# A change to a kernel

A Trainium2 kernel in Tile for eight cores. Each change is traced through the code before it is run; then its result is given, and at the end why.

## The reference

~~~python
import jax, jax.numpy as jnp
from jax import lax
import numpy as np
D_MODEL = 1024
BATCH = 1
SEQ = 2048
DEPTH = 1
CHUNK = 64
Q_BLOCK = 128
EPS = 1e-6
SB_HEADS = 8
SB_HEAD_DIM = 64
SB_WIDTH = SB_HEADS * SB_HEAD_DIM
MLA_HEADS = 8
MLA_NOPE_DIM = 64
MLA_ROPE_DIM = 32
MLA_V_DIM = 64
MLA_Q_LORA = 384
MLA_KV_LORA = 256
MLA_QK_DIM = MLA_NOPE_DIM + MLA_ROPE_DIM
MLA_WIDTH = MLA_HEADS * MLA_V_DIM
ROPE_THETA = 10000.0
N_BRANCH = 2
IN_SPLIT_SIZES = (SB_WIDTH, SB_WIDTH, SB_WIDTH, SB_WIDTH,
                  MLA_Q_LORA, MLA_KV_LORA, MLA_ROPE_DIM, MLA_WIDTH,
                  N_BRANCH * D_MODEL)
IN_COLS = sum(IN_SPLIT_SIZES)
kernel_name = "hybrid_stickbreaking_mla_gated_block"
def rmsnorm(x, g):
    x32 = x.astype(jnp.float32)
    inv = lax.rsqrt(jnp.mean(x32 * x32, axis=-1, keepdims=True) + EPS)
    return (x32 * inv).astype(x.dtype) * g
def rope_tables(seq_len):
    half = MLA_ROPE_DIM // 2
    inv_freq = ROPE_THETA ** (-jnp.arange(half, dtype=jnp.float32) / half)
    ang = jnp.arange(seq_len, dtype=jnp.float32)[:, None] * inv_freq[None, :]
    return jnp.cos(ang), jnp.sin(ang)
def apply_rope(x, cos, sin):
    half = x.shape[-1] // 2
    x32 = x.astype(jnp.float32)
    x1, x2 = x32[..., :half], x32[..., half:]
    c, s = cos[None, :, None, :], sin[None, :, None, :]
    return jnp.concatenate([x1 * c - x2 * s, x1 * s + x2 * c], axis=-1).astype(x.dtype)
def to_query_blocks(q):
    b, s, h, d = q.shape
    return q.reshape(b, s // Q_BLOCK, Q_BLOCK, h, d).transpose(1, 0, 3, 2, 4)
def from_query_blocks(o):
    nb, b, h, qb, d = o.shape
    return o.transpose(1, 0, 3, 2, 4).reshape(b, nb * qb, h, d)
def stick_breaking_attention(q, k, v):
    seq_len = q.shape[1]
    scale = q.shape[-1] ** -0.5
    key_pos = jnp.arange(seq_len)
    qb = to_query_blocks(q)
    def block(args):
        q_blk, i = args
        q_pos = i * Q_BLOCK + jnp.arange(Q_BLOCK)
        z = jnp.einsum("bhqd,bshd->bhqs", q_blk, k).astype(jnp.float32) * scale
        strict = key_pos[None, :] < q_pos[:, None]
        log_beta = jax.nn.log_sigmoid(z)
        log_1m = jnp.where(strict, jax.nn.log_sigmoid(-z), 0.0)
        later = lax.cumsum(log_1m, axis=3, reverse=True) - log_1m
        w = jnp.where(strict, jnp.exp(log_beta + later), 0.0)
        return jnp.einsum("bhqs,bshd->bhqd", w.astype(v.dtype), v)
    o = lax.map(block, (qb, jnp.arange(qb.shape[0])))
    return from_query_blocks(o)
def chunk_causal_softmax_attention(q, k, v):
    seq_len = q.shape[1]
    scale = q.shape[-1] ** -0.5
    key_chunk = jnp.arange(seq_len) // CHUNK
    qb = to_query_blocks(q)
    def block(args):
        q_blk, i = args
        q_chunk = (i * Q_BLOCK + jnp.arange(Q_BLOCK)) // CHUNK
        allowed = key_chunk[None, :] <= q_chunk[:, None]
        z = jnp.einsum("bhqd,bshd->bhqs", q_blk, k).astype(jnp.float32) * scale
        p = jax.nn.softmax(jnp.where(allowed, z, -jnp.inf), axis=-1)
        return jnp.einsum("bhqs,bshd->bhqd", p.astype(v.dtype), v)
    o = lax.map(block, (qb, jnp.arange(qb.shape[0])))
    return from_query_blocks(o)
def setup_float32(seed: int = 0) -> dict:
    key = jax.random.key(0)
    ks = jax.random.split(key, 16)
    f32 = jnp.float32
    def nrm(k, shape, fan_in):
        return jax.random.normal(k, shape, f32) * (fan_in ** -0.5)
    def gain(k, n):
        return 1.0 + 0.01 * jax.random.normal(k, (DEPTH, n), f32)
    return {
        "x": jax.random.normal(ks[0], (BATCH, SEQ, D_MODEL), f32),
        "norm_in_g": gain(ks[1], D_MODEL),
        "w_in": nrm(ks[2], (DEPTH, D_MODEL, IN_COLS), D_MODEL),
        "b_gate": 0.1 * jax.random.normal(ks[3], (DEPTH, N_BRANCH * D_MODEL), f32),
        "q_norm_g": gain(ks[4], MLA_Q_LORA),
        "w_q_up": nrm(ks[5], (DEPTH, MLA_Q_LORA, MLA_HEADS * MLA_QK_DIM), MLA_Q_LORA),
        "kv_norm_g": gain(ks[6], MLA_KV_LORA),
        "w_kv_up": nrm(ks[7], (DEPTH, MLA_KV_LORA, MLA_HEADS * (MLA_NOPE_DIM + MLA_V_DIM)), MLA_KV_LORA),
        "w_o_sb": nrm(ks[8], (DEPTH, SB_WIDTH, D_MODEL), SB_WIDTH),
        "w_o_mla": nrm(ks[9], (DEPTH, MLA_WIDTH, D_MODEL), MLA_WIDTH),
        "w_out": nrm(ks[10], (DEPTH, D_MODEL, D_MODEL), D_MODEL),
        "norm_f_g": 1.0 + 0.01 * jax.random.normal(ks[11], (D_MODEL,), f32),
    }
def reference_float32(x, norm_in_g, w_in, b_gate, q_norm_g, w_q_up, kv_norm_g, w_kv_up,
              w_o_sb, w_o_mla, w_out, norm_f_g):
    b, s, _ = x.shape
    cos, sin = rope_tables(s)
    offsets = [int(o) for o in np.cumsum(IN_SPLIT_SIZES)[:-1]]
    for l in range(DEPTH):
        h = rmsnorm(x, norm_in_g[l])
        proj = jnp.einsum("bsd,de->bse", h, w_in[l])
        (q_sb, k_sb, v_sb, gate_sb, c_q, c_kv, k_rope,
         gate_mla, gate_logits) = jnp.split(proj, offsets, axis=-1)
        o_sb = stick_breaking_attention(
            q_sb.reshape(b, s, SB_HEADS, SB_HEAD_DIM),
            k_sb.reshape(b, s, SB_HEADS, SB_HEAD_DIM),
            v_sb.reshape(b, s, SB_HEADS, SB_HEAD_DIM)).reshape(b, s, SB_WIDTH)
        y_sb = jnp.einsum("bsc,cd->bsd", o_sb * jax.nn.silu(gate_sb), w_o_sb[l])
        q = jnp.einsum("bsr,re->bse", rmsnorm(c_q, q_norm_g[l]), w_q_up[l])
        q = q.reshape(b, s, MLA_HEADS, MLA_QK_DIM)
        q_nope, q_rope = q[..., :MLA_NOPE_DIM], q[..., MLA_NOPE_DIM:]
        q_rope = apply_rope(q_rope, cos, sin)
        kv = jnp.einsum("bsr,re->bse", rmsnorm(c_kv, kv_norm_g[l]), w_kv_up[l])
        kv = kv.reshape(b, s, MLA_HEADS, MLA_NOPE_DIM + MLA_V_DIM)
        k_nope, v_mla = kv[..., :MLA_NOPE_DIM], kv[..., MLA_NOPE_DIM:]
        k_rope = apply_rope(k_rope[:, :, None, :], cos, sin)
        q_full = jnp.concatenate([q_nope, q_rope], axis=-1)
        k_full = jnp.concatenate(
            [k_nope, jnp.broadcast_to(k_rope, (b, s, MLA_HEADS, MLA_ROPE_DIM))], axis=-1)
        o_mla = chunk_causal_softmax_attention(q_full, k_full, v_mla).reshape(b, s, MLA_WIDTH)
        y_mla = jnp.einsum("bsc,cd->bsd", o_mla * jax.nn.silu(gate_mla), w_o_mla[l])
        g = jax.nn.sigmoid(gate_logits + b_gate[l]).reshape(b, s, N_BRANCH, D_MODEL)
        merged = g[:, :, 0, :] * y_sb + g[:, :, 1, :] * y_mla
        x = x + jnp.einsum("bsd,de->bse", merged, w_out[l])
    return rmsnorm(x, norm_f_g)
_drawn_inputs = setup_float32
def setup_float32(seed=0):
    import zlib
    import numpy as np
    out = dict(_drawn_inputs(seed))
    spreads = {}
    factors = {'norm_in_g': 8.0, 'b_gate': 7.292, 'q_norm_g': 8.0, 'kv_norm_g': 8.0, 'norm_f_g': 5.653}
    for name, (base, spread) in spreads.items():
        noise = np.random.default_rng([zlib.crc32(name.encode()), seed]).standard_normal(out[name].shape)
        drawn = base * np.exp(spread * noise) if base else spread * noise
        out[name] = __import__('jax').numpy.asarray(drawn.astype(out[name].dtype))
    for name, factor in factors.items():
        out[name] = (out[name] * factor).astype(out[name].dtype)
    return out
def setup_inputs():
    return {k: jnp.asarray(v).astype(jnp.bfloat16) for k, v in setup_float32(0).items()}
def reference(**inputs):
    out = reference_float32(**{k: v.astype(jnp.float32) for k, v in inputs.items()})
    return jax.tree.map(lambda v: v.astype(jnp.bfloat16), out)
~~~

## The kernel

This version passes the check below.

~~~python
import numpy as np
import ml_dtypes
import concourse.bass as bass
from concourse import mybir
F32 = mybir.dt.float32
BF = mybir.dt.bfloat16
HF = mybir.dt.float16
ALU = mybir.AluOpType
AF = mybir.ActivationFunctionType
AX = mybir.AxisListType
GROUPS = [list(range(8))]
EPS = 1e-6
NEG = -1.0e30
def input_shard_spec():
    return {}
def _rope_table():
    half = 16
    inv = (10000.0 ** (-np.arange(half, dtype=np.float32) / half)).astype(np.float32)
    out = np.zeros((8, 128, 2, 256), np.float32)
    for r in range(8):
        pos = np.concatenate([Q * 512 + r * 64 + np.arange(64) for Q in range(4)]).astype(np.float32)
        ang = inv[:, None] * pos[None, :]
        c, s = np.cos(ang), np.sin(ang)
        for hh in range(4):
            b = hh * 32
            out[r, b:b + 16, 0] = c
            out[r, b + 16:b + 32, 0] = c
            out[r, b:b + 16, 1] = -s
            out[r, b + 16:b + 32, 1] = s
    return out
def _consts():
    c = np.zeros((128, 1344), np.float32)
    c[:, 0:128] = np.eye(128)
    a = np.arange(128)[:, None]
    b = np.arange(128)[None, :]
    c[:, 128:256] = NEG
    key = a // 64 * 64 + (a - 1) % 64
    c[:, 256:384] = np.where(key < b, 0.0, NEG)
    c[0:64, 384:448] = NEG
    c[64:128, 448:512] = NEG
    c[:, 512:640] = np.where(key >= b, 1.0, 0.0)
    c[:, 640:768] = 1.0
    c[:, 960:1088] = np.eye(128, k=1) - np.eye(128)
    c[127, 1088] = 1.0
    c[127, 1216:1344] = 1.0
    c[:, 768:896] = NEG
    c[64:128, 896:960] = NEG
    return c.astype(ml_dtypes.bfloat16)
def kernel(tc, ins, outs):
    nc = tc.nc
    out = outs[0]
    x = ins["x"]
    w_in = ins["w_in"]
    pid = nc.sync.partition_id()
    ET = mybir.EngineType
    class Door:
        def __init__(self, outs_, sems, stream=None):
            self.outs, self.n, self.stream, self.cc = outs_, sems, stream, None
        def send(self, o, i, gather=False):
            if self.cc is None:
                with tc.collective(replica_groups=GROUPS, shared_outs=self.outs, sems=self.n, stream=self.stream) as self.cc:
                    self.sems = list(self.cc.sems)
                    self.go(o, i, gather)
            else:
                self.go(o, i, gather)
        def go(self, o, i, gather):
            s = self.sems.pop(0)
            if gather:
                n = self.cc.remote_dma_broadcast_einops(o, i, remote_sem=s, repeat="R p f -> S p R f")
            else:
                n = self.cc.remote_dma_broadcast_einops(o, i, remote_sem=s, rearrange="R p S f -> S p R f")
            self.cc.wait_inc(s, n, acquire=[o])
    def a2a(*pairs):
        door = Door([o for o, _ in pairs], len(pairs))
        for o, i in pairs:
            door.send(o, i)
    def after(ins_, dep):
        tc.add_manual_dep(ins_.ins, dep.ins.name, mybir.DependencyInfo(mybir.DependencyClass.Sync, mybir.DependencyReason.DATA), reason="queue order of the loads")
    P = tc.sbuf_pool(name="pers", bufs=1)
    man = tc.manual_schedule(engines={ET.PE, ET.Activation, ET.DVE, ET.SP, ET.Pool})
    with P as P, man:
        guard = [tc.psum_pool(name="ps", bufs=1)]
        ps = guard[0].__enter__()
        bank = [ps]
        def zt(name="z", dtype=F32):
            k = len(bank)
            return bank[-1].tile([128, (1024, 512, 512)[k - 1] * (4 // mybir.dt.size(dtype))], dtype, name=name, tag="zkb"[k - 1], bufs=(3, 8, 6)[k - 1])
        def banks(name):
            guard.pop().__exit__(None, None, None)
            guard.append(tc.psum_pool(name=name, bufs=1, reuse_waits="tile"))
            bank.append(guard[0].__enter__())
        def split(z, a):
            return z[:].rearrange("p (a b) -> p a b", a=a)
        cst = P.tile([128, 1344], BF, name="cst")
        ident = cst[:, 0:128]
        tri1 = cst[:, 256:384]
        tri2 = cst[:, 128:384]
        mask_m1 = cst[:, 384:448]
        mask_m2 = cst[:, 448:512]
        upto = cst[:, 512:640]
        allk = cst[:, 640:768]
        shd = cst[:, 960:1088]
        sh0 = cst[:, 1088:1216]
        last = cst[:, 1216:1344]
        identh = P.tile([128, 128], HF, name="identh")
        nhalf = P.tile([128, 1], F32, name="nhalf")
        x_sb = P.tile([128, 2, 1024], BF, name="x_sb")
        xT = P.tile([128, 8, 256], HF, name="xT")
        vecT = P.tile([128, 32], F32, name="vecT")
        nQK = P.tile([128, 2048], HF, name="nQK")
        nKQ = P.tile([128, 2048], HF, name="nKQ")
        vN = P.tile([128, 16, 64], HF, name="vN")
        dV = P.tile([128, 16, 64], HF, name="dV")
        nM = P.tile([97, 2, 2048], HF, name="nM")
        vaug = P.tile([128, 16, 65], HF, name="vaug")
        gsig = P.tile([128, 16, 256], HF, name="gsig")
        silug = P.tile([128, 8, 256], HF, name="silug")
        wgr = P.tile([128, 8, 8, 2, 64], BF, name="wgr", tag="wgr", bufs=1)
        wgl = [P.tile([128, 8, 1024], BF, name="wgl0", tag="wgl0", bufs=1)]
        cd = nc.inline_tensor(_consts(), name="cst_tab")
        rd = nc.inline_tensor(_rope_table(), name="rope_tab")
        win_v = w_in[0].rearrange("(k p) c -> p k c", p=128)
        nc.vector.memset(nhalf[:], -0.5)
        nc.gpsimd.memset(nM[96:97, 1, :], 1.0)
        nc.gpsimd.memset(vaug[:, :, 64:65], 2.0)
        L = {3: P.tile([128, 16, 512], HF, name="L3", tag="L3", bufs=1)}
        def qcols(tile, lo, hi, Q, c0):
            return tile[lo:hi, Q * 512 + c0:(Q + 1) * 512]
        soft_list = [(Q, pr) for Q in (3, 2, 1, 0) for pr in range(2 * Q + 1, -1, -1)]
        def softs(n):
            tiles = []
            for Q, pr in soft_list[:n]:
                z2 = zt("zs") if len(bank) == 1 else None
                for i, (kk, qq, lo) in enumerate(((nKQ, nQK, 0), (nQK, nKQ, 64))):
                    kt = 2 * pr + i
                    c0 = max(0, kt - 4 * Q) * 128
                    z = z2[:, i * 512:(i + 1) * 512] if z2 is not None else zt("zs")[:]
                    nc.tensor.matmul(z[:, c0:512], kk[lo:lo + 64, kt * 128:(kt + 1) * 128], qcols(qq, lo, lo + 64, Q, c0), start=True, stop=kt < 4 * Q)
                    tiles.append((Q, kt, c0, z))
            for Q, kt, c0, z in tiles:
                if kt >= 4 * Q:
                    nc.tensor.matmul(z[:, c0:c0 + 128], ident, tri1, start=False, stop=True)
            for Q, kt, c0, z in tiles:
                nc.scalar.activation(L[Q][:, kt, c0:512], z[:, c0:512], AF.Softplus)
            del soft_list[:n]
        carry = {}
        def gate(i):
            def unit(e):
                z = zt("zg")
                fused = len(bank) == 3
                b = 8 + (0, 2, 1, 3, 0, 0)[i] * 4 + e
                bias = vecT[:, b:b + 1]
                for k in range(8):
                    lw = wgr[:, k, (i - 4) * 4 + e, :, :] if i >= 4 else wgl[i // 2][:, k, ((i % 2) * 4 + e) * 128:((i % 2) * 4 + e + 1) * 128]
                    nc.tensor.matmul(z[:, 0:256], lw, xT[:, k, :], start=(k == 0), stop=(k == 7))
                if i >= 4:
                    nc.vector.tensor_copy(silug[:, (i - 4) * 4 + e, :], z[:, 0:256])
                elif fused:
                    nc.scalar.activation(gsig[:, i * 4 + e, :], z[:, 0:256], AF.Tanh, bias=bias, scale=0.5)
                else:
                    nc.vector.tensor_scalar(gsig[:, i * 4 + e, :], z[:, 0:256], 0.5, bias, ALU.mult, ALU.add)
            return [lambda e=e: unit(e) for e in range(4)]
        def sums(Q, kt):
            Lq, nk = L[Q], 4 * Q + 4
            if kt == nk - 1:
                carry[Q, kt] = None
            elif kt == nk - 2:
                carry[Q, kt] = (Lq[:, nk - 1, 256:512], 256)
            else:
                s = P.tile([128, 512], HF, name="s", tag="s", bufs=14)
                eng = nc.gpsimd if len(bank) == 3 and Q == 2 else nc.vector
                if kt == nk - 3:
                    eng.memset(s[:, 0:256], 0.0)
                    eng.tensor_tensor(s[:, 256:512], Lq[:, nk - 1, 256:512], Lq[:, nk - 2, 256:512], ALU.add)
                else:
                    eng.tensor_tensor(s[:], carry[Q, kt + 1][0], Lq[:, kt + 1, :], ALU.add)
                carry[Q, kt] = (s[:], 0)
        order = [(Q, kt) for Q in (2, 0, 1) for kt in range(4 * Q + 3, -1, -1)]
        done = [0]
        def soft_ready(Q, kt):
            return all((Q, pr) not in soft_list for pr in range((kt + 1) // 2, 2 * Q + 2))
        def more(n, lim):
            for _ in range(n):
                if done[0] < min(lim, len(order)) and soft_ready(*order[done[0]]):
                    sums(*order[done[0]])
                    done[0] += 1
        def mix(u, v):
            keyed = [((i + 0.5) / len(l), j, f) for j, l in enumerate((u, v)) for i, f in enumerate(l)]
            return [f for _, _, f in sorted(keyed, key=lambda t: t[:2])]
        def pace(units, slots):
            for _ in range(-(-len(units) // slots)):
                if units:
                    units.pop(0)()
        with tc.sbuf_pool(name="ph1", bufs=1) as S:
            wqk = S.tile([128, 8, 1024], BF, name="wqk", tag="wqk", bufs=1)
            wv = S.tile([128, 8, 512], BF, name="wv", tag="wv", bufs=1)
            wc = S.tile([128, 8, 672], BF, name="wc", tag="wc", bufs=1)
            wqu = S.tile([128, 3, 768], BF, name="wqu")
            wkvu = S.tile([128, 2, 1024], BF, name="wkvu")
            rope = S.tile([128, 2, 256], F32, name="rope")
            vec = S.tile([8, 128], BF, name="vec")
            vec2 = S.tile([32, 128], BF, name="vec2")
            st = S.tile([128, 8], F32, name="st")
            wz = S.tile([128, 512], BF, name="wz")
            nc.vector.memset(wz[:], 0.0)
            zw = zt("zw")
            for i in range(13):
                nc.tensor.matmul(zw[:, 0:512], wz[:, 0:128], wz[:], start=True, stop=True)
            xv = x[0].rearrange("(t h s) d -> h s t d", t=2, h=2)
            for h in range(2):
                nc.sync.dma_start(out=x_sb[h * 64:h * 64 + 64], in_=xv[h, bass.ds(pid * 64, 64)])
            nc.scalar.dma_start(out=cst[:], in_=cd[:, :])
            nc.scalar.dma_start(out=vec[0:8, :], in_=ins["norm_in_g"][0].rearrange("(a b) -> a b", b=128))
            nc.scalar.activation(st[:, 7:8], nhalf[:], AF.Abs_reciprocal_sqrt)
            nc.scalar.dma_start(out=vec2[0:16, :], in_=ins["b_gate"][0].rearrange("(a b) -> a b", b=128))
            nc.scalar.dma_start(out=vec2[16:19, :], in_=ins["q_norm_g"][0].rearrange("(a b) -> a b", b=128))
            nc.scalar.dma_start(out=vec2[19:21, :], in_=ins["kv_norm_g"][0].rearrange("(a b) -> a b", b=128))
            for i in range(2):
                nc.sync.dma_start(out=wqk[:, :, i * 512:(i + 1) * 512], in_=win_v[:, :, i * 512:(i + 1) * 512])
            nc.sync.dma_start(out=wc[:], in_=win_v[:, :, 2048:2720])
            nc.sync.dma_start(out=wqu[:], in_=ins["w_q_up"][0].rearrange("(k p) c -> p k c", p=128))
            nc.sync.dma_start(out=wkvu[:], in_=ins["w_kv_up"][0].rearrange("(k p) c -> p k c", p=128))
            nc.sync.dma_start(out=wv[:], in_=win_v[:, :, 1024:1536])
            nc.sync.dma_start(out=rope[:], in_=rd[bass.ds(pid, 1), :, :, :].rearrange("o p a b -> (o p) a b"))
            sqj = S.tile([128, 2, 1024], BF, name="sqj", tag="sM", bufs=1)
            nc.vector.tensor_copy(identh[:], ident)
            for t in range(2):
                nc.scalar.activation(sqj[:, t, 0:512], x_sb[:, t, 0:512], AF.Square, accum_out=st[:, t:t + 1])
                nc.vector.scalar_tensor_tensor(sqj[:, t, 512:1024], x_sb[:, t, 512:1024], 1.0, x_sb[:, t, 512:1024], ALU.mult, ALU.mult, accum_out=st[:, 2 + t:3 + t])
            vp = ps.tile([128, 2048], BF, name="vp", tag="z", bufs=3)
            nc.tensor.transpose(vp[:, 0:8], vec[0:8, :], cst[0:8, 0:8])
            dg = S.tile([128, 2, 128], HF, name="dg")
            hps = []
            for t in range(2):
                nc.vector.tensor_scalar(st[:, 2 + t:3 + t], st[:, 2 + t:3 + t], 1.0 / 1024, EPS, ALU.mult, ALU.add)
                nc.scalar.activation(st[:, 4 + t:5 + t], st[:, t:t + 1], AF.Abs_reciprocal_sqrt, scale=1.0 / 1024, bias=st[:, 2 + t:3 + t])
                nc.vector.tensor_scalar(dg[:, t, :], identh[:], st[:, 4 + t:5 + t], None, ALU.mult)
                if t == 0:
                    nc.vector.tensor_copy(vecT[:, 0:8], vp[:, 0:8])
                hp = zt("hp")
                hps.append(hp)
                for k in range(8):
                    nc.tensor.matmul(hp[:, k * 128:(k + 1) * 128], x_sb[:, t, k * 128:(k + 1) * 128], dg[:, t, :], start=True, stop=True)
            for t in range(2):
                ts_ = slice(t * 128, (t + 1) * 128)
                nc.vector.tensor_tensor(xT[:, 0:4, ts_], split(hps[t], 8)[:, 0:4], vecT[:, 0:4].unsqueeze(2).to_broadcast([128, 4, 128]), ALU.mult)
                for k in range(4, 8):
                    nc.scalar.activation(xT[:, k, ts_], hps[t][:, k * 128:(k + 1) * 128], AF.Copy, scale=vecT[:, k:k + 1])
            def heads(z, dst, cols, scale=1.0, act=2):
                zz = split(z, 4)
                dv = dst[:, :, cols].rearrange("p (a e) f -> p a e f", e=2)
                for i in range(4):
                    a, e = i // 2 * 2, i % 2
                    o, v = dv[:, a:a + 2, e, :], zz[e * 64:e * 64 + 64, a:a + 2]
                    got = nc.scalar.mul(o, v, scale) if i < act else nc.vector.tensor_scalar_mul(o, v, scale)
                return got
            sQK = S.tile([128, 8, 256], HF, name="sQK")
            for i in range(2):
                z = zt()
                for e in range(4):
                    c0 = (i * 4 + e) * 128
                    for k in range(8):
                        nc.tensor.matmul(z[:, e * 256:(e + 1) * 256], wqk[:, k, c0:c0 + 128], xT[:, k, :], start=(k == 0), stop=(k == 7))
                qk_done = heads(z, sQK[i * 64:(i + 1) * 64], slice(0, 256), 0.125 if i == 0 else 1.0)
            rQK = S.tile([128, 8, 256], HF, name="rQK")
            rKQ = S.tile([128, 8, 256], HF, name="rKQ")
            a2a((rQK[:], sQK[:]), (rKQ[0:64], sQK[64:128]), (rKQ[64:128], sQK[0:64]))
            wg = S.tile([128, 8, 1024], BF, name="wg", tag="wqk", bufs=1)
            for i in range(2):
                d = nc.sync.dma_start(out=wg[:, :, i * 512:(i + 1) * 512], in_=win_v[:, :, (1536, 2720)[i]:(2048, 3232)[i]])
                after(d, qk_done)
            for i in range(2):
                d = nc.sync.dma_start(out=wgl[0][:, :, i * 512:(i + 1) * 512], in_=win_v[:, :, 3232 + i * 1024:3744 + i * 1024])
                after(d, qk_done)
            vp = ps.tile([128, 2048], BF, name="vp2", tag="z", bufs=3)
            nc.tensor.transpose(vp[:, 0:21], vec2[0:21, :], cst[0:21, 0:21])
            nc.vector.tensor_copy(vecT[:, 8:29], vp[:, 0:21])
            nc.vector.tensor_scalar_mul(vecT[:, 8:24], vecT[:, 8:24], 0.5)
            gsc = S.tile([128, 5], F32, name="gsc")
            nc.vector.tensor_scalar_mul(gsc[:, 0:3], vecT[:, 24:27], float(np.sqrt(384.0 / 96.0)))
            nc.vector.tensor_scalar_mul(gsc[:, 3:5], vecT[:, 27:29], 16.0)
            ones = S.tile([128, 128], BF, name="ones")
            nc.vector.memset(ones[:], 1.0)
            wkr = S.tile([128, 8, 64], BF, name="wkr")
            nc.vector.tensor_copy(wkr[:, :, 0:32], wc[:, :, 640:672])
            nc.vector.tensor_copy(wkr[:, :, 32:48], wc[:, :, 656:672])
            nc.vector.tensor_copy(wkr[:, :, 48:64], wc[:, :, 640:656])
            wqr = S.tile([128, 3, 2, 8, 32], BF, name="wqr")
            wqu_v = wqu[:].rearrange("p k (h e) -> p k h e", e=96)
            wqn = S.tile([128, 3, 8, 64], BF, name="wqn")
            wkn = S.tile([128, 2, 8, 64], BF, name="wkn")
            wkv_v = wkvu[:].rearrange("p k (h e) -> p k h e", e=128)
            for j in range(3):
                nc.vector.tensor_copy(wqn[:, j], wqu_v[:, j, :, 0:64])
            for j in range(2):
                nc.vector.tensor_copy(wkn[:, j], wkv_v[:, j, :, 0:64])
            for j in range(3):
                nc.vector.tensor_copy(wqr[:, j, 0, :, :], wqu_v[:, j, :, 64:96])
                nc.vector.tensor_copy(wqr[:, j, 1, :, 0:16], wqu_v[:, j, :, 80:96])
                nc.vector.tensor_copy(wqr[:, j, 1, :, 16:32], wqu_v[:, j, :, 64:80])
            latA, latB = zt("latA"), zt("latB")
            dsts = [latA[:, 0:256], latA[:, 256:512], latA[:, 512:768], latB[:, 0:256], latB[:, 256:512], latA[0:64, 768:1024]]
            sq = S.tile([128, 5, 256], BF, name="sq")
            for j in (0, 1, 2, 5, 3, 4):
                for k in range(8):
                    lw = wkr[:, k, :] if j == 5 else wc[:, k, j * 128:(j + 1) * 128]
                    nc.tensor.matmul(dsts[j], lw, xT[:, k, :], start=(k == 0), stop=(k == 7))
                if j == 2:
                    nc.scalar.activation(sq[:, 0:3, :], latA[:, 0:768].rearrange("p (a b) -> p a b", a=3), AF.Square)
            nc.scalar.activation(sq[:, 3:5, :], latB[:, 0:512].rearrange("p (a b) -> p a b", a=2), AF.Square)
            sM = S.tile([96, 8, 512], HF, name="sM", tag="sM", bufs=1)
            kt1 = S.tile([32, 256], F32, name="kt1")
            kt2 = S.tile([32, 256], F32, name="kt2")
            nc.vector.tensor_tensor(kt1[:], latA[0:32, 768:1024], rope[0:32, 0, :], ALU.mult)
            nc.vector.tensor_tensor(kt2[:], latA[32:64, 768:1024], rope[32:64, 1, :], ALU.mult)
            nc.vector.tensor_tensor(kt1[:], kt1[:], kt2[:], ALU.add)
            for eng, o, i, hi in ((nc.gpsimd, nKQ, rKQ, 0), (nc.vector, nQK, rQK, 0), (nc.gpsimd, nQK, rQK, 1), (nc.vector, nKQ, rKQ, 1)):
                ov = o[hi * 64:hi * 64 + 64].rearrange("p (q r f) -> p q r f", q=4, r=8)
                iv = i[hi * 64:hi * 64 + 64].rearrange("p r (q f) -> p q r f", q=4)
                if eng is nc.vector:
                    eng.tensor_copy(ov, iv)
                else:
                    eng.tensor_copy(ov[:, :, :, 1:64], iv[:, :, :, 0:63])
                    eng.tensor_copy(ov[:, :, :, 0:1], iv[:, :, :, 63:64])
            sV = [S.tile([128, 8, 2, 2, 64], HF, name=f"sV{b}") for b in range(2)]
            def vrows(z, b, t):
                nc.scalar.copy(sV[b][:, :, t, 0, :], z.rearrange("p (a b) -> p a b", a=8))
            def vdup(b):
                nc.gpsimd.tensor_copy(sV[b][0:64, :, :, 1, :], sV[b][64:128, :, :, 0, :])
                nc.gpsimd.tensor_copy(sV[b][64:128, :, :, 1, :], sV[b][0:64, :, :, 0, :])
            def values(b):
                return rVV[:, b], sV[b][:].rearrange("p s t v f -> p s (t v f)")
            zv = [ps.tile([128, 512], F32, name=f"zv{t}", tag=("pvs", "pvm")[t], bufs=1) for t in range(2)]
            for t in range(2):
                for k in range(8):
                    nc.tensor.matmul(zv[t][:], xT[:, k, t * 128:(t + 1) * 128], wv[:, k, :], start=(k == 0), stop=(k == 7))
                if t == 0:
                    for b, js in ((0, (0, 1, 2)), (1, (3, 4))):
                        for i, j in enumerate(js):
                            nc.tensor.matmul(latB[:, 512 + b * 256:768 + b * 256], ones[:], sq[:, j, :], start=(i == 0), stop=(i == len(js) - 1))
            cn = S.tile([128, 5, 256], HF, name="cn")
            inv = S.tile([128, 2, 256], F32, name="inv")
            nc.vector.tensor_scalar(inv[:, 0, :], latB[:, 512:768], 384.0 * EPS, None, ALU.add)
            nc.vector.tensor_scalar(inv[:, 1, :], latB[:, 768:1024], 256.0 * EPS, None, ALU.add)
            nc.scalar.activation(inv[:], inv[:], AF.Abs_reciprocal_sqrt)
            for j in (3, 4, 0, 1, 2):
                nc.vector.scalar_tensor_tensor(cn[:, j, :], dsts[j], gsc[:, j:j + 1], inv[:, 0 if j < 3 else 1, :], ALU.mult, ALU.mult)
            for t in range(2):
                vrows(zv[t][:], 0, t)
            nc.gpsimd.tensor_copy(sM[64:96, :, 256:512], kt1[:].unsqueeze(1).to_broadcast([32, 8, 256]))
            vdup(0)
            z = zt()
            for t in range(2):
                for j in range(2):
                    nc.tensor.matmul(z[:, t * 512:(t + 1) * 512], cn[:, 3 + j, t * 128:(t + 1) * 128], wkv_v[:, j, :, 64:128], start=(j == 0), stop=(j == 1))
            for t in range(2):
                vrows(z[:, t * 512:(t + 1) * 512], 1, t)
            vdup(1)
            z = zt()
            for e in range(4):
                for j in range(2):
                    nc.tensor.matmul(z[:, e * 256:(e + 1) * 256], wkn[:, j, e * 2:e * 2 + 2, :], cn[:, 3 + j, :], start=(j == 0), stop=(j == 1))
            heads(z, sM[0:64], slice(256, 512))
            softs(1)
            z = zt()
            for v in range(2):
                for q4 in range(2):
                    for j in range(3):
                        o = (v * 2 + q4) * 256
                        nc.tensor.matmul(z[:, o:o + 256], wqr[:, j, v, q4 * 4:q4 * 4 + 4, :], cn[:, j, :], start=(j == 0), stop=(j == 2))
            r1 = S.tile([128, 2, 256], HF, name="r1")
            r2 = S.tile([128, 2, 256], HF, name="r2")
            zz = split(z, 4)
            nc.vector.tensor_tensor(r1[:], zz[:, 0:2], rope[:, 0, :].unsqueeze(1).to_broadcast([128, 2, 256]), ALU.mult)
            nc.vector.tensor_tensor(r2[:], zz[:, 2:4], rope[:, 1, :].unsqueeze(1).to_broadcast([128, 2, 256]), ALU.mult)
            for i in range(4):
                nc.vector.tensor_tensor(sM[64:96, :, 0:256].rearrange("p (q i) f -> p i q f", i=4)[:, i], r1[i * 32:(i + 1) * 32], r2[i * 32:(i + 1) * 32], ALU.add)
            z = zt()
            for e in range(4):
                for j in range(3):
                    nc.tensor.matmul(z[:, e * 256:(e + 1) * 256], wqn[:, j, e * 2:e * 2 + 2, :], cn[:, j, :], start=(j == 0), stop=(j == 2))
            heads(z, sM[0:64], slice(0, 256), act=3)
            rM = S.tile([96, 8, 512], HF, name="rM", tag="wc", bufs=1)
            rVV = S.tile([128, 2, 8, 256], HF, name="rVV", tag="wv", bufs=1)
            a2a(values(0), values(1), (rM[:], sM[:]))
            for k in range(8):
                nc.gpsimd.tensor_copy(wgr[:, k].rearrange("p h b d -> p b h d"), wg[:, k, :].rearrange("p (b h d) -> p b h d", b=2, h=8))
            def assemble_qk():
                for i in range(2):
                    got = nc.vector.tensor_copy(nM[0:96, i, :].rearrange("p (q r f) -> p q r f", q=4, r=8), rM[:, :, i * 256:(i + 1) * 256].rearrange("p r (q f) -> p q r f", q=4))
                return got
            def assemble_v():
                for b in range(2):
                    rv = rVV[:, b].rearrange("p r (t v f) -> p t v r f", t=2, v=2)
                    for hi in range(2):
                        for par in range(2):
                            o = (vaug[:, :, 0:64] if b else vN[:]).rearrange("p (t q j) f -> p t q j f", t=2, q=2)
                            for t in range(2):
                                nc.gpsimd.tensor_copy(o[hi * 64:hi * 64 + 64, t, par], rv[hi * 64:hi * 64 + 64, t, par ^ hi, hi::2, :])
            units = gate(0) + gate(1)
            banks("ps2")
            got = None
            while len(soft_list) > 12:
                softs(min(2, len(soft_list) - 12))
                pace(units, (len(soft_list) - 11) // 2 + 1)
                if got is None and len(soft_list) <= 15:
                    got = assemble_qk()
            assemble_v()
        with tc.sbuf_pool(name="ph2", bufs=1, reuse_waits="tile") as S:
            wgl.append(S.tile([128, 8, 1024], BF, name="wgl1", tag="wgl1", bufs=1))
            for Q in (1, 2, 0):
                L[Q] = S.tile([128, 4 * Q + 4, 512], HF, name=f"L{Q}", tag=f"L{Q}", bufs=1)
            for Q in (2, 1, 0):
                for i in (1, 3):
                    nc.gpsimd.memset(L[Q][:, 4 * Q + i, (i - 1) * 128:i * 128], 0.0)
            wo = S.tile([128, 2, 4, 1024], BF, name="wo")
            gfb = S.tile([128, 512], BF, name="gfb")
            x4 = S.tile([128, 4, 512], BF, name="x4")
            pvs, pvm = {}, {}
            osend = [S.tile([128, 8, 64], BF, name=f"os{t}") for t in range(4)]
            orecv = [S.tile([128, 8, 64], BF, name=f"or{t}") for t in range(4)]
            def tanhs(Q):
                cols = slice(Q * 64, Q * 64 + 64)
                th = S.tile([128, 8, 64], HF, name="th", tag="th", bufs=2)
                def silu():
                    nc.scalar.activation(th[:], silug[:, :, cols], AF.Tanh, scale=0.5)
                def sig():
                    nc.scalar.activation(gsig[:, 0:8, cols], gsig[:, 0:8, cols], AF.Tanh)
                    nc.vector.scalar_tensor_tensor(silug[:, :, cols], th[:], 1.0, silug[:, :, cols], ALU.add, ALU.mult)
                return [silu, sig]
            def diffv():
                for t in range(2):
                    zz = zt("zd")[:]
                    nc.tensor.matmul(zz, shd, vN[:, t * 8:(t + 1) * 8, :], start=True, stop=False)
                    if t == 0:
                        nc.tensor.matmul(zz[:, 64:512], sh0, vN[:, 0:7, :], start=False, stop=True)
                    else:
                        nc.tensor.matmul(zz, sh0, vN[:, 7:15, :], start=False, stop=True)
                    nc.vector.tensor_copy(dV[:, t * 8:(t + 1) * 8], zz.rearrange("p (a b) -> p a b", a=8))
            def sb_tile(Q, pr, i, w):
                kt = 2 * pr + i
                c0 = max(0, kt - 4 * Q) * 128
                z = zt("zb")
                ca = None if Q == 3 else carry[Q, kt]
                nc.tensor.matmul(z[:, c0:512], upto, L[Q][:, kt, c0:512], start=True, stop=ca is None)
                if ca is not None:
                    c1 = max(c0, ca[1])
                    nc.tensor.matmul(z[:, c1:512], allk, ca[0][:, c1 - ca[1]:], start=False, stop=True)
                if Q == 3 and kt > 0:
                    row = L[Q][64:65, kt - 1, c0:512]
                    nc.vector.scalar_tensor_tensor(row, z[0:1, c0:512], 30000.0, row, ALU.min, ALU.add)
                nc.scalar.activation(w[:, i, c0:512], z[:, c0:512], AF.Exp, scale=-1.0)
            def sb_pv(Q, pr, w):
                if Q not in pvs:
                    pvs[Q] = bank[2].tile([128, 512], F32, name="pvs", tag="pvs", bufs=1)[:, 0:256].rearrange("p (a b) -> p a b", a=4)
                for i in (1, 0):
                    kt = 2 * pr + i
                    for j in range(max(0, kt - 4 * Q), 4):
                        nc.tensor.matmul(pvs[Q][:, j, :], w[:, i, j * 128:(j + 1) * 128], dV[:, kt, :], start=(kt == 4 * Q + 3 and j == 3), stop=False)
                        if kt == 0:
                            jt = 4 * Q + j
                            nc.tensor.matmul(pvs[Q][:, j, :], last, vN[:, jt, :], start=False, stop=(j == 3))
            def mla_z(Q, pr):
                diag = pr >= 2 * Q
                p = S.tile([128, 2, 512], BF, name="p", tag="p", bufs=3)
                for i in range(2):
                    kt = 2 * pr + i
                    c0 = max(0, kt - 4 * Q) * 128
                    z = zt("zm")
                    nc.tensor.matmul(z[:, c0:512], nM[:, 1, kt * 128:(kt + 1) * 128], nM[:, 0, Q * 512 + c0:(Q + 1) * 512], start=True, stop=not diag)
                    if diag:
                        nc.tensor.matmul(z[:, c0:c0 + 64], ident, mask_m2, start=False, stop=True)
                    nc.scalar.activation(p[:, i, c0:512], z[:, c0:512], AF.Exp)
                return p
            def mla_pv(Q, pr, p):
                if Q not in pvm:
                    pvm[Q] = bank[2].tile([128, 512], F32, name="pvm", tag="pvm", bufs=1)[:, 0:260].rearrange("p (a b) -> p a b", a=4)
                for i in range(2):
                    kt = 2 * pr + i
                    for j in range(max(0, kt - 4 * Q), 4):
                        nc.tensor.matmul(pvm[Q][:, j, :], p[:, i, j * 128:(j + 1) * 128], vaug[:, kt, :], start=(kt == 0 and j == 0), stop=(kt == 4 * Q + 3))
            def mla_max(Q):
                mc = S.tile([128, 4, 4], F32, name="mc", tag="mc", bufs=2)
                mb = S.tile([128, 4], HF, name="mb", tag="mb", bufs=2)
                wide = 4
                nch = (4 * Q + 4) // wide
                def unit(j, c):
                    n = min(wide, 4 * Q + j + 1 - c * wide)
                    z = zt("zx")
                    for h in range(0, n, 4):
                        m = min(4, n - h)
                        fin = c == nch - 1 and h + 4 >= n
                        nc.tensor.matmul(z[:, h * 128:(h + m) * 128], nM[0:96, 0, (4 * Q + j) * 128:(4 * Q + j + 1) * 128], nM[0:96, 1, (c * wide + h) * 128:(c * wide + h + m) * 128], start=True, stop=not fin)
                        if fin:
                            nc.tensor.matmul(z[:, n * 128 - 64:n * 128], ident, mask_m1, start=False, stop=True)
                    nc.vector.tensor_reduce(mc[:, j, c:c + 1], z[:, 0:n * 128], AX.X, ALU.max)
                def most():
                    nc.vector.tensor_reduce(mb[:], mc[:, :, 0:nch], AX.X, ALU.max)
                def turn():
                    mt = zt("mt")
                    for j in range(4):
                        nc.tensor.matmul(mt[0:1, j * 128:(j + 1) * 128], mb[:, j:j + 1], ident, start=True, stop=True)
                    nc.vector.tensor_scalar_mul(nM[96:97, 0, Q * 512:(Q + 1) * 512], mt[0:1, 0:512], -1.0)
                parts = [(j, c) for j in range(4) for c in range(nch)]
                if Q < 2:
                    return [lambda a=a, b=b: (unit(*a), unit(*b)) for a, b in zip(parts[::2], parts[1::2])] + [most, turn]
                return [lambda a=a: unit(*a) for a in parts] + [most, turn]
            def finish_quad(Q):
                ob = S.tile([128, 4, 128], BF, name="ob", tag="ob", bufs=2)
                rec = S.tile([128, 4, 1], F32, name="rec", tag="rec", bufs=2)
                nc.vector.reciprocal(rec[:], pvm[Q][:, :, 64:65])
                nc.vector.tensor_scalar_mul(ob[:, :, 0:64], pvs[Q], 0.5)
                nc.vector.tensor_tensor(ob[:, :, 64:128], pvm[Q][:, :, 0:64], rec[:].to_broadcast([128, 4, 64]), ALU.mult)
                def turn():
                    tr = zt("tr", BF)
                    for j in range(4):
                        nc.tensor.transpose(tr[:, j * 128:(j + 1) * 128], ob[:, j, :], ident)
                    nc.vector.tensor_copy(osend[Q][:], tr[:, 0:512].rearrange("p (a b) -> p a b", a=8))
                    door_o.send(orecv[Q][:], osend[Q][:])
                return turn
            class Final:
                def __init__(self, Q):
                    self.Q = Q
                    self.cols = slice(Q * 64, Q * 64 + 64)
                    self.og = S.tile([128, 2, 4, 64], BF, name="og", tag="og", bufs=2)
                    self.mT = S.tile([128, 8, 64], BF, name="mT", tag="mT", bufs=2)
                    self.st = S.tile([128, 4], F32, name="st2", tag="st2", bufs=2)
                    self.tt = [S.tile([128, 8, 64], BF, name=f"tt{h}", tag=f"tt{h}", bufs=2) for h in range(2)]
                def gated(self):
                    for br in range(2):
                        b = slice(br * 64, br * 64 + 64)
                        for par in range(2):
                            nc.vector.tensor_tensor(self.og[par * 64:par * 64 + 64, br], orecv[self.Q][b, par::2, :], silug[b, par::2, self.cols], ALU.mult)
                def y(self, h):
                    z = zt("y")
                    for br in range(2):
                        for c in range(4):
                            for hp in range(4):
                                o = (br * 4 + c) * 64
                                nc.tensor.matmul(z[:, o:o + 64], wo[:, br, hp, (h * 4 + c) * 128:(h * 4 + c + 1) * 128], self.og[:, br, hp, :], start=(hp == 0), stop=(hp == 3))
                    t = self.tt[h]
                    nc.vector.scalar_tensor_tensor(t[:], gsig[:, h * 8:h * 8 + 8, self.cols], 1.0, z[:, 0:512].rearrange("p (a f) -> p a f", a=8), ALU.add, ALU.mult)
                    nc.vector.tensor_tensor(self.mT[:, h * 4:h * 4 + 4, :], t[:, 0:4], t[:, 4:8], ALU.add)
                def project(self, part=None):
                    if part != 1:
                        self.z = zt("zo")
                    for ct in range(8) if part is None else range(part * 4, part * 4 + 4):
                        for half in range(2):
                            nc.tensor.matmul(self.z[half * 64:half * 64 + 64, 0:512], self.mT[:, ct, :], wout[:, ct, half * 512:(half + 1) * 512], start=(ct == 0), stop=(ct == 7))
                    if part == 0:
                        return
                    self.r = S.tile([128, 512], F32, name="r", tag="r", bufs=2)
                    j2 = S.tile([128, 512], BF, name="j2", tag="j2", bufs=1)
                    nc.vector.scalar_tensor_tensor(self.r[:], self.z[:, 0:512], 0.5, x4[:, self.Q, :], ALU.mult, ALU.add)
                    nc.scalar.activation(j2[:], self.r[:], AF.Square, accum_out=self.st[:, 0:1])
                def norm(self):
                    Q, st = self.Q, self.st
                    for a, b in ((0, 64), (64, 0)):
                        nc.vector.tensor_scalar(st[a:a + 64, 1:2], st[b:b + 64, 0:1], 1.0 / 1024, EPS, ALU.mult, ALU.add)
                    nc.vector.scalar_tensor_tensor(st[:, 3:4], st[:, 0:1], 1.0 / 1024, st[:, 1:2], ALU.mult, ALU.add)
                    nc.gpsimd.tensor_tensor(st[:, 2:3], st[:, 3:4], nhalf[:], ALU.pow)
                    self.of = S.tile([128, 512], BF, name="of", tag="of", bufs=2)
                    nc.vector.scalar_tensor_tensor(self.of[:], self.r[:], st[:, 2:3], gfb[:], ALU.mult, ALU.mult)
                def gather(self):
                    Q = self.Q
                    ev = evs[Q]
                    for hp_ in (slice(0, 64), slice(64, 128)) if Q == 1 else (slice(0, 128),):
                        door_f[Q].send(ev[hp_], self.of[hp_], gather=True)
                    for half in range(2):
                        ov = out[0, Q * 512:(Q + 1) * 512, half * 512:(half + 1) * 512].rearrange("(r p) d -> p r d", p=64)
                        nc.sync.dma_start(out=ov, in_=ev[half * 64:half * 64 + 64])
                def units(self):
                    return [self.gated, lambda: self.y(0), lambda: self.y(1), self.project, self.norm, self.gather]
            for i in range(2):
                d = nc.sync.dma_start(out=wgl[1][:, :, i * 512:(i + 1) * 512], in_=win_v[:, :, 3744 + i * 1024:4256 + i * 1024])
                after(d, got)
            for i in range(2):
                d = nc.sync.dma_start(out=wo[:, i], in_=ins[("w_o_sb", "w_o_mla")[i]][0].rearrange("(h p) c -> p h c", p=128))
                after(d, got)
            for half in range(2):
                hp_ = slice(half * 64, half * 64 + 64)
                nc.sync.dma_start(out=gfb[hp_], in_=ins["norm_f_g"][half * 512:(half + 1) * 512].rearrange("(o d) -> o d", o=1).to_broadcast([64, 512]))
                for Q in range(4):
                    nc.sync.dma_start(out=x4[hp_, Q, :], in_=x_sb[(Q % 2) * 64:(Q % 2) * 64 + 64, Q // 2, half * 512:(half + 1) * 512])
            units = mix(mla_max(3), gate(4) + gate(5))
            while soft_list:
                softs(min(2, len(soft_list)))
                pace(units, len(soft_list) // 2 + 1)
            diffv()
            banks("ps3")
            wout = P.tile([128, 8, 1024], BF, name="wout", tag="wgl0", bufs=1)
            nc.sync.dma_start(out=wout[:], in_=ins["w_out"][0].rearrange("(k p) c -> p k c", p=128))
            def steps(*lists):
                return [lambda l=l: [u() for u in l] for l in lists]
            def pause(n):
                return [lambda: None] * n
            f = {Q: None for Q in range(4)}
            def final(Q):
                f[Q] = Final(Q)
                return f[Q].units()
            work = {
                3: lambda: mix(gate(2) + gate(3), mla_max(2)),
                2: lambda: mix(mla_max(1) + mla_max(0), tanhs(3) + pause(1) + final(3)),
                0: lambda: tanhs(2),
                1: lambda: steps(tanhs(0), tanhs(1), final(2)[:1], [lambda: f[2].y(0)], [lambda: f[2].y(1)], [lambda: f[2].project()] + final(0)[:1], [lambda: f[2].norm(), lambda: f[2].gather()], []),
            }
            def landing(Qs):
                for Q in Qs:
                    evp, evt = {3: (P, "L3"), 2: (S, "L2"), 1: (P, "wgr"), 0: (S, "wgl1")}[Q]
                    evs[Q] = evp.tile([128, 8, 512], BF, name="ev", tag=evt, bufs=1)
                door = Door([evs[Q][:] for Q in Qs], len(Qs) + (0 in Qs), stream="out")
                for Q in Qs:
                    door_f[Q] = door
            evs, door_f = {}, {}
            door_o = Door([o[:] for o in orecv], 4)
            prev = None
            for Q in (3, 2, 0, 1):
                n = 2 * Q + 2
                units = work[Q]()
                slots = 2 * n
                for i in range(n):
                    w = S.tile([128, 2, 512], HF, name="w", tag="w", bufs=3)
                    sb_tile(Q, n - 1 - i, 1, w)
                    if Q < 3:
                        sb_tile(Q, n - 1 - i, 0, w)
                    if prev:
                        sb_pv(prev[0], prev[2], prev[3])
                    pace(units, slots)
                    slots -= 1
                    if Q == 3:
                        sb_tile(Q, n - 1 - i, 0, w)
                    p = mla_z(Q, i)
                    if prev:
                        mla_pv(prev[0], prev[1], prev[4])
                        if prev[0] != Q:
                            turn = finish_quad(prev[0])
                            if Q == 1:
                                units[1:2] = steps([turn, units[1]])
                            else:
                                units.insert(min(2, len(units)), turn)
                            if Q != 1:
                                landing({2: (3,), 0: (2, 0, 1)}[Q])
                    if Q < 3 or i >= 1:
                        ahead = (0 if Q == 3 else order.index((Q, 2 * (n - 1 - i)))) + 11
                        more(max(0, min(3, ahead - done[0])), 40)
                    pace(units, slots)
                    slots -= 1
                    prev = (Q, i, n - 1 - i, w, p)
            f[1] = Final(1)
            sb_pv(1, 0, prev[3])
            mla_pv(1, 3, prev[4])
            turn = finish_quad(1)
            f[0].y(0)
            turn()
            f[0].y(1)
            f[0].project()
            f[1].gated()
            f[0].norm()
            f[0].gather()
            f[1].y(0)
            f[1].y(1)
            f[1].project()
            f[1].norm()
            f[1].gather()
            guard.pop().__exit__(None, None, None)
~~~

## The check

Each version is built for the chip and then run in the instruction-level simulator with its race detector on. The run must end, and the outputs must be finite and agree with the reference within bounds. A version can fail by a data race, a semaphore race, a deadlock, NaN or inf, wrong values, a read of memory that it has not written, or a refusal by the build. The simulator fills memory that was never written with NaN and refuses most reads of bytes that still belong to an earlier tile. Tile gives a tile its slot at its first write; tiles of one tag take their slots in the order in which the code first writes them, while other ready work may be reordered; a deadlock over slots is found when the kernel is built. The race detector takes semaphore waits and drains, with what follows from them, as order. Queue order serves between TensorE's matmuls and transposes, except in the row-tile case below; on another engine it does not order a compute instruction's write after an earlier compute instruction's read, whatever the distance. It also counts as data races, when nothing orders them, two engines on one PSUM bank and 32-partition quadrant, reads included; two matmuls from different row tiles of one tiling mode into one bank and quadrant; and two Pool instructions in which different Q7 cores both read or both write the same 16 partitions, the cores being counted from each operand's start partition. A wait on an engine's compute instruction covers its earlier compute instructions. Most reads of SBUF or PSUM bytes last written under another tensor's name are refused, padding included.

## Change 1, to the kernel above

~~~diff
--- before.py
+++ after.py
@@ -168,14 +168,14 @@
                 carry[Q, kt] = (Lq[:, nk - 1, 256:512], 256)
             else:
                 s = P.tile([128, 512], HF, name="s", tag="s", bufs=14)
-                eng = nc.gpsimd if len(bank) == 3 and Q == 2 else nc.vector
+                eng = nc.gpsimd if len(bank) == 3 and Q != 1 else nc.vector
                 if kt == nk - 3:
                     eng.memset(s[:, 0:256], 0.0)
                     eng.tensor_tensor(s[:, 256:512], Lq[:, nk - 1, 256:512], Lq[:, nk - 2, 256:512], ALU.add)
                 else:
                     eng.tensor_tensor(s[:], carry[Q, kt + 1][0], Lq[:, kt + 1, :], ALU.add)
                 carry[Q, kt] = (s[:], 0)
-        order = [(Q, kt) for Q in (2, 0, 1) for kt in range(4 * Q + 3, -1, -1)]
+        order = [(Q, kt) for Q in (0, 2, 1) for kt in range(4 * Q + 3, -1, -1)]
         done = [0]
         def soft_ready(Q, kt):
             return all((Q, pr) not in soft_list for pr in range((kt + 1) // 2, 2 * Q + 2))
@@ -599,22 +599,22 @@
                 f[Q] = Final(Q)
                 return f[Q].units()
             work = {
-                3: lambda: mix(gate(2) + gate(3), mla_max(2)),
-                2: lambda: mix(mla_max(1) + mla_max(0), tanhs(3) + pause(1) + final(3)),
-                0: lambda: tanhs(2),
-                1: lambda: steps(tanhs(0), tanhs(1), final(2)[:1], [lambda: f[2].y(0)], [lambda: f[2].y(1)], [lambda: f[2].project()] + final(0)[:1], [lambda: f[2].norm(), lambda: f[2].gather()], []),
+                3: lambda: mix(gate(2) + gate(3), mla_max(2) + mla_max(0)),
+                0: lambda: tanhs(3),
+                2: lambda: mix(mla_max(1) + tanhs(0) + tanhs(2), final(3) + pause(1) + final(0)),
+                1: lambda: steps(tanhs(1), *[[]] * 6, final(2)[:1]),
             }
             def landing(Qs):
                 for Q in Qs:
                     evp, evt = {3: (P, "L3"), 2: (S, "L2"), 1: (P, "wgr"), 0: (S, "wgl1")}[Q]
                     evs[Q] = evp.tile([128, 8, 512], BF, name="ev", tag=evt, bufs=1)
-                door = Door([evs[Q][:] for Q in Qs], len(Qs) + (0 in Qs), stream="out")
+                door = Door([evs[Q][:] for Q in Qs], len(Qs) + (1 in Qs), stream="out")
                 for Q in Qs:
                     door_f[Q] = door
             evs, door_f = {}, {}
             door_o = Door([o[:] for o in orecv], 4)
             prev = None
-            for Q in (3, 2, 0, 1):
+            for Q in (3, 0, 2, 1):
                 n = 2 * Q + 2
                 units = work[Q]()
                 slots = 2 * n
@@ -638,8 +638,8 @@
                                 units[1:2] = steps([turn, units[1]])
                             else:
                                 units.insert(min(2, len(units)), turn)
-                            if Q != 1:
-                                landing({2: (3,), 0: (2, 0, 1)}[Q])
+                            if Q != 2:
+                                landing({0: (3, 0), 1: (2, 1)}[Q])
                     if Q < 3 or i >= 1:
                         ahead = (0 if Q == 3 else order.index((Q, 2 * (n - 1 - i)))) + 11
                         more(max(0, min(3, ahead - done[0])), 40)
@@ -650,13 +650,13 @@
             sb_pv(1, 0, prev[3])
             mla_pv(1, 3, prev[4])
             turn = finish_quad(1)
-            f[0].y(0)
+            f[2].y(0)
             turn()
-            f[0].y(1)
-            f[0].project()
+            f[2].y(1)
+            f[2].project()
             f[1].gated()
-            f[0].norm()
-            f[0].gather()
+            f[2].norm()
+            f[2].gather()
             f[1].y(0)
             f[1].y(1)
             f[1].project()
~~~

### Trace

1. The hunks, in order.
 - `eng`: the carry sums of Q=0 move from VectorE to GpSimd. Tag `s`, 14 slots, HF `[128, 512]`.
 - `order`: Q from (2, 0, 1) to (0, 2, 1). This sets the first-write order of tag `s`.
 - `work`: `mla_max(0)` moves into work[3], `tanhs(3)` into work[0]; work[2] becomes `mix(mla_max(1) + tanhs(0) + tanhs(2), final(3) + pause(1) + final(0))`; work[1] keeps `tanhs(1)` and `final(2)[:1]`. Touches `nM`, `silug`, `gsig`, `th`, `og`, `mT`, `tt0/1`.
 - `landing`: the extra semaphore follows `1 in Qs`.
 - Main loop: Q in (3, 0, 2, 1). Landings move to Q=0 with (3, 0) and to Q=1 with (2, 1).
 - Tail: `f[0]` becomes `f[2]`.

2. GpSimd sums for Q=0. `more` runs only after `banks("ps3")`, so `len(bank) == 3`. Operands are `s` and `L[0]`, both SBUF, both starting at partition 0, HF, with memset and tensor add. The Trainium skill's GPSIMD page gives each core its own 16 partitions, so chained sums stay within one core's partitions. Is `L[0]` fully written? (0,1) reads `Lq[:, 3, 256:512]`, where 256:384 is memset with i=3 and 384:512 comes from Softplus, and `Lq[:, 2, 256:512]`, from Softplus with c0=256. (0,0) reads `L[0][:, 1, :]`: 0:128 memset with i=1, the rest Softplus. Closed.

3. Slots of `s`. Q=0 makes 2 tiles (kt 1, 0), Q=2 makes 10, Q=1 makes 6: 18 over 14 slots. `order` has 4+12+8 = 24 entries. During Q=3, `ahead` is 11 and `done` runs 3, 6, 9, 11 from i=1. Q=0 takes it to 12 and 14. For Q=2, `order.index((2, 2*(5-i)))` = 5+2i, so `ahead` = 16+2i and `done` runs 16, 18, 20, 22, 24. Tile 15 is (1,3), order index 20, emitted at Q=2 i=3. It reuses the slot of (0,1), whose readers are the (0,0) sum and `sb_tile(0, 0, 1, w)`, both earlier. Tile 17, (1,1), index 22, comes at i=4 and reuses the slot of (2,9), read by `sb_tile` at i=1 and by the (2,8) sum. The last, tile 18, reuses (2,8), also read at i=1. No cycle.

4. Is each carry present when `sb_tile` asks? Q=0 needs entries 0..3 with 11 done. Q=2 i=0 needs (2,11) and (2,10), entries 4 and 5, with 14 done; i=5 needs entries 14 and 15 with 24 done. Q=1 starts with all 24. No missing key.

5. `nM[96:97, 0, ...]` for `mla_z`. `mla_max(2)` (12+2 units) and `mla_max(0)` (2+2) sit in work[3] with 8 gate units: 26 units over 16 slots. `pace` takes the ceiling and at slots=1 takes all that remain, so both `turn` units are emitted before Q=0 begins. `mla_max(1)` is in work[2], before Q=1. Tag `mc` is first written in the order Q=3, 2, 0, 1. Closed.

6. Landings and semaphores. At Q=0 i=0, `landing((3, 0))` takes `L3` and `wgl1`. All `L[3]` reads are in Q=3's `sb_tile` calls; `wgl1` is read by gates 2 and 3, drained in work[3]. At Q=1, `landing((2, 1))` takes `L2`, after every Q=2 sum and tile, and `wgr`, whose gates 4 and 5 are long done. Each `ev` needs 8 KiB; `L2` has 12, the others 16. Sends: door (3, 0) makes one each, 2 semaphores; door (2, 1) makes one for Q=2 and two halves for Q=1, 3 semaphores, `len(Qs) + (1 in Qs)` = 3. Every `self.sems.pop(0)` has an entry. On stream "out" the two sends of the first door precede those of the second: gathers 3 and 0 are in work[2], gathers 2 and 1 in the tail.

7. work[0]: 2 units, 4 slots. The first `pace` emits `silu(3)`; `turn(3)` is inserted at min(2, 1)=1; then come `sig(3)` and, at i=1, `turn(3)`. So `tanhs(3)` is complete before `final(3)` in work[2]. Closed for Q=3.

8. work[2]: does `tanhs(0)` precede `final(0)`? `mix` sorts by `((i + 0.5) / len(l), j)`. List u: `mla_max(1)` has 8 parts zipped into 4 pairs plus `most` and `turn`, 6 units, then `silu0`, `sig0`, `silu2`, `sig2`: 10 units. List v: 6 + 1 + 6 = 13 units.
 - `silu0`, index 6 of 10: 0.65. `sig0`, index 7: 0.75.
 - `gated` of Q=0, index 7 of 13: 7.5/13 = 0.577. `y(0)`, index 8: 0.654. `y(1)`, index 9: 0.731. `project`: 0.808.
 So `f[0].gated`, `f[0].y(0)` and `f[0].y(1)` are all emitted before `sig0`. The inserted `turn(0)` goes in near the front and does not change these relative positions.

9. What does `gated` read then? `silug[b, par::2, self.cols]` with cols 0:64. Those bytes were last written by `nc.vector.tensor_copy(silug[:, (i - 4) * 4 + e, :], z[:, 0:256])`: the raw gate projection. Only `sig` turns it into (tanh(z/2)+1)·z through `scalar_tensor_tensor(silug[:, :, cols], th[:], 1.0, silug[:, :, cols], ALU.add, ALU.mult)`. So `og` of Q=0 holds o·z where o·2·silu(z) is needed.

10. The branch gates suffer too. `gsig` rows 0..7 came from gates 0 and 1 with the bank list shorter than 3, through `tensor_scalar(..., 0.5, bias, ALU.mult, ALU.add)`, so they are pre-activations. Their Tanh is in `sig`. `y(0)` uses `gsig[:, 0:8, cols]` plus 1.0 before that Tanh, so an unbounded argument+1 stands where 2·sigmoid belongs. `y(1)` uses rows 8..15, which gates 2 and 3 wrote with Tanh already; those are right, though `og` is not.

11. Could a dependency reorder this? The read precedes the later write in the code, so it is a read-then-overwrite dependency; Tile makes `sig0` wait for `gated`, which fixes the wrong order in place. The engines run a manual schedule in code order. The bytes are written, so there is no NaN fill, and nothing is unordered. Size: `norm_in_g` is scaled by 8, so the projection has a spread near 8. For z=-8, raw z gives -8 where about -0.005 is right; for z=+8 it gives 8 against 16. Output rows 0..511 are affected, a quarter of the output, and the values stay finite: `nhalf` pow still acts on a positive mean square.

12. Remaining places. Q=2: `sig2` is the last u unit, before work[1], and `final(2)[:1]` is in the eighth step of work[1], so order holds. `units[1:2]` at Q=1 i=0 acts on 7 remaining units; `turn(2)` comes before `gated2`. Tail: `f[2].y`, `project`, `norm` and `gather` follow. Tag `og` is first written in the order 3, 0, 2, 1 with two slots; Q=2's write waits for Q=3's `y` matmuls, already emitted. No cycle. Q=1's `tanhs(1)` is the first step of work[1]. Closed.

13. Weighing. Carries, slots, semaphores and landings close. The fault of steps 8 to 10 is fixed in the emitted order and so holds on every schedule: the Q=0 block is gated with unactivated `silug` and `gsig`. The forecast is a run that ends, with finite outputs that miss the reference in the first 512 rows.

Verdict before the run: it gives wrong values (chance of passing: 3 in 100).

### Result

The version gave wrong values.

~~~text
AssertionError: relative error 4.969164e-01 > 2e-2
assert 0.49691642799573704 < 0.02
~~~

## Trying a fix

Steps 8 to 10 found this: work[2] emits `f[0].gated`, `y(0)` and `y(1)` before `sig0`. Raw `silug` and, in `y(0)`, raw `gsig` spoil output rows 0..511, so the whole-output relative error 4.969164e-01 exceeds 2e-2. The repair must put `tanhs(0)` before `final(0)`.

~~~diff
--- before.py
+++ after.py
@@ -602,5 +602,5 @@
                 3: lambda: mix(gate(2) + gate(3), mla_max(2) + mla_max(0)),
                 0: lambda: tanhs(3),
-                2: lambda: mix(mla_max(1) + tanhs(0) + tanhs(2), final(3) + pause(1) + final(0)),
+                2: lambda: mix(tanhs(0) + mla_max(1) + tanhs(2), final(3) + pause(1) + final(0)),
                 1: lambda: steps(tanhs(1), *[[]] * 6, final(2)[:1]),
             }
~~~

`sig0` now has key 1.5/10 = 0.15 and `gated` of Q=0 keeps 7.5/13 = 0.577, so both activations precede their readers. `mla_max(1)` still ends inside work[2], before Q=1, and `th` keeps its first-write order 3, 0, 2, 1. Unit counts, slots and semaphores stay the same. The remaining risk is a second fault that the wrong values hid, in the landings or the moved sums; neither shows one when recounted. Chance of passing: 88 in 100.

The patched version passed the check.

The patched version passed in the simulator and was not run on a chip. The patch cures the fault by moving the producers ahead of their readers in work[2], and every part of the change stays. It gives up only the later placing of `tanhs(0)`; the `mla_max(1)` units now come after it. The code shows no other place to mend: `sig2` is still the last unit of its list. The pass fits the rows the cause names, but no run measured them.

## Why change 1 failed

The rule that decides the case comes from the code: a later write cannot serve an earlier read, and a tracked dependency only fixes that order in place. In the first kernel `steps` protected these lines: `tanhs(0)` was the first list of work[1], and `final(0)[:1]` stood in the sixth. A chip would compute the same wrong values, since the order is fixed in the program.

The trace in hindsight. The forecast of the trace was right. Step 8 decided it by comparing keys inside `mix`, and steps 9 and 10, which follow what each read then finds, hold as well. The 18 tiles over 14 slots of step 3 and the 26 units over 16 slots of step 5 also recount.

The pass of the patched version bears out steps 2 to 7 on carries, slots and landings, which the patch left alone. That the damage was confined to the first 512 rows, as step 13 says, rests on the code, since the message gives one error for the comparison. No second fault showed.

To carry over. When a change puts a producer and its consumer into different lists that are interleaved by fractional position, compute each one's key from the list lengths and check that the last in-place write comes before the first read that needs its result. A dependency tracker preserves the emitted order, right or wrong.
